# A change to a kernel

A Trainium2 kernel in raw Bass. Each change is traced through the code before it is run; then its result is given, and at the end why.

## The inputs

From the reference program:

~~~python
D_MODEL = 1024
BATCH = 1
SEQ = 256
DEPTH = 2
MLA_HEADS = 8
MLA_Q_RANK = 256
MLA_KV_RANK = 128
MLA_NOPE = 64
MLA_ROPE = 32
MLA_V = 64
MOBA_HEADS = 8
MOBA_HEAD_DIM = 64
MOBA_BLOCK = 256
MOBA_TOPK = 3
MOBA_Q_CHUNK = 32
RET_HEADS = 4
RET_QK_DIM = 64
RET_V_DIM = 128
RET_CHUNK = 128
RET_THETA = 10000.0
ROPE_THETA = 500000.0
PARTIAL_ROPE_DIV = 4
ATTN_Q_BLOCK = 128
D_FF = 4 * D_MODEL
NORM_EPS = 1e-6
GN_EPS = 1e-5
NEG_INF = -1e30
MOBA_W = MOBA_HEADS * MOBA_HEAD_DIM
RET_QK_W = RET_HEADS * RET_QK_DIM
RET_V_W = RET_HEADS * RET_V_DIM
MLA_OUT_W = MLA_HEADS * MLA_V
IN_SPLIT_SIZES = (MLA_Q_RANK, MLA_KV_RANK, MLA_ROPE,
                  MOBA_W, MOBA_W, MOBA_W,
                  RET_QK_W, RET_QK_W, RET_V_W, RET_V_W,
                  D_MODEL, D_MODEL, D_MODEL)
IN_COLS = sum(IN_SPLIT_SIZES)
IN_SPLIT_IDX = tuple(int(i) for i in np.cumsum(IN_SPLIT_SIZES)[:-1])
GRID_W = 64
PLE_DIM = 256
EPS = 1e-6
GLA_HEADS = 4
GLA_DK = 128
GLA_DV = 256
def setup_inputs(seed=0):
    out = dict(first_inputs(seed))
    for name, value in second_inputs(seed + 1).items():
        if name != "x":
            out[name + "_2"] = value
    return out
def setup_inputs(seed=0):
    import zlib
    import numpy as np
    out = dict(_drawn_inputs(seed))
    spreads = {}
    factors = {'mla_q_norm': 8.0,
     'mla_kv_norm': 5.047,
     'ret_gn_w': 3.911,
     'ret_gn_b': 3.734,
     'g_q_norm_2': 8.0,
     'g_k_norm_2': 8.0}
    for name, (base, spread) in spreads.items():
        noise = np.random.default_rng([zlib.crc32(name.encode()), seed]).standard_normal(out[name].shape)
        drawn = base * np.exp(spread * noise) if base else spread * noise
        out[name] = __import__('jax').numpy.asarray(drawn.astype(out[name].dtype))
    for name, factor in factors.items():
        out[name] = (out[name] * factor).astype(out[name].dtype)
    return out
~~~

## The kernel

This version passes the check below. Parts that the changes do not touch are left out, as marked.

~~~python
from contextlib import ExitStack
import numpy as np
import concourse.bass as bass
from concourse import mybir
F32 = mybir.dt.float32
F32R = mybir.dt.float32r
ALU = mybir.AluOpType
ACT = mybir.ActivationFunctionType
AX = mybir.AxisListType
P = 128
TOK = 256
NT = TOK // P
# ... lines 13 to 25 left out
GLA_H, GLA_K, GLA_V, GLA_R, GLA_CHUNK = 4, 128, 256, 16, 64
# ... lines 27 to 79 left out
RING = 4
# ... lines 81 to 84 left out
    def __init__(self, ln, name, weight, tag, k_tiles, col, n, to=0):
        self.ln, self.name, self.weight, self.tag, self.k_tiles = ln, name, weight, tag, k_tiles
        self.col, self.n, self.to = col, n, to
# ... lines 88 to 107 left out
    up = [Chunk(ln, "up", "w_mlp_up", "f", KD, c, COLS, 4 * (c // COLS)) for c in range(0, D_FF, COLS)]
# ... lines 109 to 131 left out
SIGNALS = {
# ... lines 133 to 185 left out
    'low_by_dve'          : [552, 0, 0],
# ... lines 187 to 192 left out
class Plan:
    def __init__(self):
        self.unit, self.base, self.size = [], [], []
        for ln in range(BLOCKS):
            made = units_first(ln) if ln < LAYERS else units_second(ln)
            self.base.append(len(self.unit))
            self.size.append(len(made))
            self.unit += made
        self.n = len(self.unit)
        assert self.n % RING == 0
        self.chunks, uses = [], [0, 0]
        for u, (c, j) in enumerate(self.unit):
            if c not in self.chunks:
                c.first = u
                c.pair = 1 - self.unit[u - 1][0].pair if u else 0
# ... lines 208 to 213 left out
        self.early = {self.base[-1] + i: i for i in range(RING)}
        self.low, made = [], {"low_by_pool": 0, "low_by_dve": 0}
        for c, j in self.unit:
            by = "low_by_pool" if c.name == "up" and c.to >= 8 else "low_by_dve"
            made[by] += 1
            self.low.append((by, made[by]))
    def by_rows(self, c, j):
        return j < 2 and c.ln >= LAYERS and (c.tag in ("f", "g") or c.tag == "x" and c.ln > LAYERS)
    def part(self, ring, u, early=None):
        c = self.unit[u][0]
        tiles, slot = (early, self.early[u]) if early is not None and u in self.early else (ring, u % RING)
        return tiles[:, slot, 0:min(2, c.k_tiles), 0:c.n]
    def before(self, u):
        return u - 2 * RING if u - RING in self.early else u - RING
    def chunk(self, ln, name, to):
        return next(c for c in self.chunks if c.ln == ln and c.name == name and c.to == to)
class Stream:
    def __init__(self, plan, unit, follow):
        self.plan, self.unit, self.follow, self.u, self.ln = plan, unit, follow, 0, 0
    def to(self, n):
        while self.u < self.plan.base[self.ln] + n:
            self.unit(self.u)
            for delay, step in self.follow:
                c = self.plan.ends.get(self.u - delay)
                if c is not None:
                    step(c)
            self.u += 1
# ... lines 241 to 244 left out
        self.ln = ln
class Counts:
    def __init__(self, sems, sent):
        self.sems, self.sent, self.seen, self.own = sems, sent, {}, {}
    def at(self, name, value):
        assert value > 0, (name, value)
        return self.sems[name], value
    def dma(self, name, n):
        return self.at(name, 16 * n)
    def next(self, name, n=1):
        self.skip(name, n)
        return self.at(name, self.seen[name])
    def skip(self, name, n):
        self.seen[name] = self.seen.get(name, 0) + n
    def up(self, name, count=1):
# ... lines 260 to 266 stand in the diff
    return ap.unsqueeze(axis).broadcast_to(shape[:axis] + [count] + shape[axis:])
HALVES = [[(g, t) for t in range(NT)] for g in range(2)]
class Banks:
    def __init__(self):
        self.given, self.uses, self.turn = {}, [0] * 4, 0
    def get(self, key, among=(0, 1, 2, 3)):
        if key not in self.given:
            b = among[self.turn % len(among)]
            self.turn += 1
            self.given[key] = (b, self.uses[b])
            self.uses[b] += 1
        return self.given[key]
# ... lines 279 to 283 left out
def x_gain(ln):
    return 8 * ln if ln < LAYERS else 32 + 8 * (ln - LAYERS)
# ... lines 286 to 289 left out
def build(nc, io, totals, sent):
    ctx = ExitStack()
    with ctx:
        def sb(name, shape, dt=F32):
            return ctx.enter_context(nc.sbuf_tensor(name, shape, dt))
        sb("edge", [P, (nc.sbuf_base + 31) // 32 * -32 % LINE // 4])
        raw = sb("raw", [P, RING, 2, COLS])
        hi = sb("hi", [P, RING, 2, COLS], F32R)
        lo = sb("lo", [P, RING, 2, COLS], F32R)
# ... lines 299 to 310 left out
        hT = [nc.alloc_sbuf_tensor_at(f"hT{i}", [P, 32, TOK], F32R, offset=big + n * 32 * TOK * 4)
              for n, i in enumerate("hl")]
# ... lines 313 to 316 left out
        def at(name, kib, shape, dt=F32, base=arena):
            return nc.alloc_sbuf_tensor_at(name, shape, dt, offset=base + int(kib * 1024))
# ... lines 319 to 341 left out
        hi_early = at("hi_early", 32, [P, RING, 2, COLS], F32R, base=big)
        lo_early = at("lo_early", 48, [P, RING, 2, COLS], F32R, base=big)
        acc = ctx.enter_context(nc.psum_tensor("acc", [P, 4, COLS], F32))
        mix = ctx.enter_context(nc.psum_tensor("mix", [P, 4, COLS], F32))
# ... lines 346 to 351 left out
        def stationary(tag, k):
            if tag in ("x", "m", "f", "g") or (tag, k // 4) in (("gla", 1), ("attn", 0)):
                return [a[:, k, :] for a in xT]
            if tag == "h":
                return [a[:, k, :] for a in hT]
            if tag == "moba":
                return [a[:, k, :] for a in mobaT]
            if tag == "ret":
                return [a[:, k, :] for a in retT]
            at_k = {"lat": k, "kv": 2, "mla": k, "pe": k, "gla": k, "attn": k - 4}[tag]
            return [a[:, at_k, :] for a in oT]
        ident = cst("ident")
        sems = {name: ctx.enter_context(nc.semaphore(name)) for name in [*totals, *ONCE]}
        L = Layout()
        L.acc, L.attn, L.attnT, L.banks, L.const, L.cst, L.gains = acc, attn, attnT, Banks(), const, cst, gains
        L.hi, L.ident, L.kT, L.kd, L.km, L.ks, L.lo = hi, ident, kT, kd, km, ks, lo
        L.mix, L.params, L.pe_rows, L.plan, L.prob, L.probT, L.proj = mix, params, pe_rows, Plan(), prob, probT, proj
        L.qT, L.qd, L.raT, L.raw, L.seenT, L.sems, L.small = qT, qd, raT, raw, seenT, sems, small
        L.soft, L.states, L.tmp, L.vm, L.x, L.y = soft, states, tmp, vm, x, y
        L.junk, L.gain_rows, L.gain_cols, L.embed, L.ple_gate, L.stationary = junk, gain_rows, gain_cols, embed, ple_gate, stationary
        L.ra_rows = ra_rows
        L.gated, L.xT = gated, xT
        L.hi_early, L.lo_early = hi_early, lo_early
        block = ctx.enter_context(nc.Block())
        @block.tensor
        def _(pe):
            tensor_program(nc, pe, Counts(sems, sent), L)
        @block.sync
        def _(sp):
            sync_program(nc, sp, Counts(sems, sent), L, io)
        @block.gpsimd
        def _(pool):
            gpsimd_program(nc, pool, Counts(sems, sent), L)
        @block.scalar
        def _(act):
            scalar_program(nc, act, Counts(sems, sent), L, io)
        @block.vector
        def _(dve):
            vector_program(nc, dve, Counts(sems, sent), L)
KV_BANKS = (((0, 0), (0, 2)), ((0, 1), (1, 3)), ((1, 2),), ((1, 1),))
PLAIN_TURNS, DECAY_UNITS = 12, (3, 5)
INTER_PAIRS = (((0, 1), (1, 0)), ((2, 0), (1, 1)), ((2, 1), (3, 0)))
MLA_START, BEHIND_TURNS = 20, 1
MLA_UNITS = [1, 2, 2, 1, 2, 1, 1, 2, 1, 0]
# ... lines 396 to 401 stand in the diff
    def fill(key, products, among=(0, 1, 2, 3)):
        b, use = L.banks.get((ln, *key), among)
        if use:
            pe.wait_ge(*n.at(f"bank{b}_drained", use))
# ... lines 406 to 414 stand in the diff
                for t in range(NT):
                    yield nc.tensor.transpose(L.mix[0:width, b, i * TOK + t * P:i * TOK + (t + 1) * P], rows(t, k), L.ident)
        fill(key, products, among)
    def turn_half(tag, g, rows, among=(0, 1, 2, 3)):
        for j in (2 * g, 2 * g + 1):
            turn((tag, j), rows, (2 * j, 2 * j + 1), among=among)
    x_tile = lambda t, k: L.x[:, t, k * P:(k + 1) * P]
    y_tile = lambda t, k: L.y[:, t, k * P:(k + 1) * P]
    def products(u, rows, tiles=(0, 1)):
        c, j = L.plan.unit[u]
        hi, lo = L.plan.part(L.hi, u, L.hi_early), L.plan.part(L.lo, u, L.lo_early)
# ... lines 426 to 430 left out
        for t in rows:
            key = (c.ln, "lat", 1) if c.tag == "kv" else (c.ln, c.tag, "rows", t, j) if L.plan.by_rows(c, j) else (c.ln, c.tag, j)
            if key not in turned:
                turned.add(key)
                emptied(key[1:])
        pe.wait_ge(*n.at("hi_ready", u + 1))
        pe.wait_ge(*n.at(*L.plan.low[u]))
        for part in tiles[:c.k_tiles]:
            k = 2 * j + part
            ah, al = L.stationary(c.tag, k)
            for t in rows:
                out = L.acc[:, 2 * c.pair + t, 0:c.n]
                for a, w in ((ah, hi), (ah, lo), (al, hi)):
                    last = nc.tensor.matmul(out, a[:, t * P:(t + 1) * P], w[:, part, :],
# ... lines 445 to 452 stand in the diff
            last = products(u, (0,))
            begun.add(u)
            if L.plan.unit[u][0].final == u:
                last.then_inc(*n.up("rows0_done"))
    def turn_rows(tag, t, rows):
        for j in range(2):
# ... lines 459 to 464 left out
    def scores_of_two(tag, h, product):
        two = [L.banks.get((ln, tag, "s", g), (0, 1, 2)) for g in (h, h + 1)]
        for b, use in two:
            if use:
                pe.wait_ge(*n.at(f"bank{b}_drained", use))
        for i in range(2):
            for g, (b, use) in zip((h, h + 1), two):
                last = product(b, g, i)
                if i:
                    last.then_inc(*n.up(f"bank{b}_filled"))
    def prob_turn(tag, h):
        pe.wait_ge(*n.next("prob_scaled"))
        def products(b):
            for i, c in enumerate((TOK, 0, P)):
                yield nc.tensor.transpose(L.mix[:, b, i * P:(i + 1) * P], L.prob[:, h % 2, c:c + P], L.ident)
        fill((tag, "t", h), products, (0, 1, 2))
    def context_of_two(tag, h, v):
        j, i = h // 4, h // 2 % 2
        b, use = L.banks.get((ln, tag, j), (3,))
        if i == 0 and use:
            pe.wait_ge(*n.at(f"bank{b}_drained", use))
# ... lines 486 to 490 left out
        if i == 1:
            last.then_inc(*n.up(f"bank{b}_filled"))
    def context(tag, h, v, dv, blocks, per):
        g, i = h // per, h % per
        b, use = L.banks.get((ln, tag, "o", g), (3,))
        if i == 0 and use:
            pe.wait_ge(*n.at(f"bank{b}_drained", use))
# ... lines 498 to 502 left out
        if i == per - 1:
            last.then_inc(*n.up(f"bank{b}_filled"))
# ... lines 505 to 526 left out
    def first_layer():
# ... lines 528 to 530 left out
        if ln == 0:
            s.to(6)
            pe.wait_ge(L.sems["gain_rows_loaded"], 16 * (len(GAIN_ROWS) - 1))
# ... lines 534 to 606 left out
    def second_layer():
# ... lines 608 to 628 left out
        pe.wait_ge(*n.dma("walpha_loaded", 8 * (ln - LAYERS + 1)))
# ... lines 630 to 648 left out
        def gla_head(h):
# ... lines 650 to 656 left out
            for first in (0, 2):
                two = [L.banks.get((ln, "gla", "kv", h, i)) for i in (first, first + 1)]
                for b, use in two:
                    pe.wait_ge(*n.at(f"bank{b}_drained", use))
                for m in range(len(KV_BANKS[first])):
                    for (b, use), pairs in zip(two, KV_BANKS[first:first + 2]):
# ... lines 663 to 665 left out
                        if m == len(pairs) - 1:
                            last.then_inc(*n.up(f"bank{b}_filled"))
# ... lines 668 to 694 left out
        for h in range(AQ_H + 2):
# ... lines 696 to 704 left out
            if h >= 2:
                g, i, kv = (h - 2) // 2, h % 2, (h - 2) // (AQ_H // AKV_H)
                b, use = L.banks.get((ln, "gqa", "o", g), (3,))
                emptied(("gqa", "t", h - 2))
                if i == 0 and use:
                    pe.wait_ge(*n.at(f"bank{b}_drained", use))
# ... lines 711 to 714 left out
                if i == 1:
                    last.then_inc(*n.up(f"bank{b}_filled"))
# ... lines 717 to 742 left out
        pe.wait_ge(*n.dma("pe_rows_loaded", ln - LAYERS + 1))
# ... lines 744 to 759 left out
        if ln + 1 < BLOCKS:
# ... lines 761 to 766 left out
            halved.add(s.u)
        s.to(160)
    def rest_of_rows(tag, u):
        first_rows(u + (3 if tag == "x" else 2))
        pe.wait_ge(*n.next("x_rows"))
        turn_rows(tag, 1, x_tile)
        first_rows(u + 4)
# ... lines 774 to 779 stand in the diff
    s = Stream(L.plan, unit, [(TURN, hidden_turn)])
    pe.wait_ge(L.sems["x0_loaded"], 16)
    turn(("x", 0), x_tile, (0, 1))
    pe.wait_ge(L.sems["x0_rest_loaded"], 16)
    turn(("x", 1), x_tile, (2, 3))
    n.skip("x_rows", NT)
    for ln in range(BLOCKS):
        s.enter(ln)
        if ln == LAYERS:
            pe.wait_ge(L.sems["const_loaded"], 32)
# ... lines 790 to 793 left out
def sync_program(nc, sp, n, L, io):
    def unit(u):
        c, j = L.plan.unit[u]
        slot = u % RING
        if u >= RING:
            sp.wait_ge(*n.at(*L.plan.low[u - RING]))
        w = io[c.weight][c.ln % LAYERS]
        if c.k_tiles == 1:
            src, dst = w[:, c.col:c.col + c.n], L.raw[:, slot, 0, 0:c.n]
        else:
            src = w[2 * j * P:(2 * j + 2) * P, c.col:c.col + c.n].rearrange("(k p) n -> p k n", p=P)
            dst = L.raw[:, slot, :, 0:c.n]
        sem, _ = n.up(f"raw{slot}_loaded")
        sp.dma_start(dst, src).then_inc(sem, 16)
    def gain(slot, row):
        if f"gain{slot}_loaded" in n.own:
            sp.wait_ge(*n.at(f"gain{slot}_free", n.own[f"gain{slot}_loaded"]))
        sem, _ = n.up(f"gain{slot}_loaded")
        sp.dma_start(L.gains[:, slot], row.partition_broadcast(P)).then_inc(sem, 16)
    def narrow(parts):
# ... lines 814 to 816 left out
        for row in parts:
            sem, _ = n.up("params_loaded")
            sp.dma_start(L.params[:, col:col + row.shape[-1]], row.partition_broadcast(P)).then_inc(sem, 16)
            col += row.shape[-1]
    s = Stream(L.plan, unit, [])
    for c, sem, units in ((slice(0, 256), "x0_loaded", 1), (slice(256, COLS), "x0_rest_loaded", 2), (slice(COLS, D), "x1_loaded", 4)):
        sp.dma_start(L.x[:, :, c], io["x"][0].rearrange("(t p) d -> p t d", p=P)[:, :, c]).then_inc(L.sems[sem], 16)
# ... lines 824 to 834 stand in the diff
        s.to(140)
    for ln in range(LAYERS, BLOCKS):
        layer = ln - LAYERS
        s.enter(ln)
        s.to(4)
        narrow([io["g_q_norm_2"][layer], io["g_k_norm_2"][layer]])
        sp.wait_ge(*n.at("tmp_free", layer + 1))
# ... lines 842 to 845 left out
        gain(0, io["g_mix_post_2"][layer])
        gain(2, io["g_ple_post_2"][layer])
        gain(1, io["g_ffn_post_2"][layer])
# ... lines 849 to 855 left out
    for t in range(NT):
        for g in range(2):
            sp.wait_ge(*n.next("x_rows"))
            c = slice(g * COLS, (g + 1) * COLS)
            sp.dma_start(out[:, t, c], L.x[:, t, c]).then_inc(L.sems["stored"], 16)
    sp.wait_ge(L.sems["stored"], 16 * 2 * NT)
X_ROWS_BEFORE_LAST = 4 * (1 + 2 * LAYERS + 3 * LAYERS - 1)
def gpsimd_program(nc, pool, n, L):
    for u in range(L.plan.n):
        if L.plan.low[u][0] == "low_by_pool":
            slot = u % RING
            pool.wait_ge(*n.dma(f"raw{slot}_loaded", u // RING + 1))
            pool.wait_ge(*n.at("hi_ready", u + 1))
            nc.gpsimd.tensor_tensor(L.lo[:, slot], L.raw[:, slot], L.hi[:, slot].bitcast(F32), ALU.subtract).then_inc(*n.up("low_by_pool"))
LOWS_AHEAD = 2
PLE_ROOT = -1024 / 27
def gain_col(L, tag, gain, k):
    at = gain + (k % 2 if tag == "gla" else k)
    return L.gain_cols[:, at:at + 1]
VAR, ROOT, NEWTON, MAXIMUM, SHIFT, SUMS, INVERSE, STATS, MOMENTS, PARTS, UNREAD = 0, 32, 64, 96, 100, 104, 120, 136, 184, 200, 204
LASTS = 136
PRE, PRE_F, VAR_X, POST, LATENT, VAR_L, PARTS_2, FINAL, SUM_2 = 208, 210, 212, 214, 216, 220, 224, 228, 230
Q_SCALE, VAR_G, ROOT_G = 232, 248, 136
NEWTON_2 = 256
HALVES_AHEAD = 3
def scalar_program(nc, act, n, L, io):
    ln = 0
    def high(u):
        slot = u % RING
        act.wait_ge(*n.dma(f"raw{slot}_loaded", u // RING + 1))
        if u in L.plan.early:
            out = next(c for c in L.plan.chunks if c.ln == BLOCKS - 2 and c.weight == "w_ffn_out_2" and c.to == COLS)
            act.wait_ge(*n.at("unit_used", out.final + 1))
        elif u >= RING:
            act.wait_ge(*n.at("unit_used", L.plan.before(u) + 1))
        nc.scalar.activation(L.plan.part(L.hi, u, L.hi_early), L.plan.part(L.raw, u), ACT.Copy).then_inc(*n.up("hi_ready"))
    def highs(end):
        for u in range(n.own.get("hi_ready", 0), min(end, L.plan.n)):
            high(u)
    def unit(u):
        highs(u + HALVES_AHEAD + 1)
    def filled(key):
        b, use = L.banks.get((ln, *key))
        act.wait_ge(*n.at(f"bank{b}_filled", use + 1))
        return b
    def empty(key, dst, width, rows=P):
        b = filled(key)
        nc.scalar.activation(dst, L.mix[0:rows, b, 0:width], ACT.Copy).then_inc(*n.up(f"bank{b}_drained"))
    def split(tag, j, tiles=2, gain=None, to=None):
        b = filled((tag, j))
        for i in range(tiles):
            dst = L.stationary(to or tag, 2 * j + i)[0]
            scale = 1.0 if gain is None else gain_col(L, tag, gain, 2 * j + i)
            last = nc.scalar.activation(dst, L.mix[:, b, i * TOK:(i + 1) * TOK], ACT.Copy if gain is None else ACT.Identity, scale=scale)
        last.then_inc(*n.up("half_ready"))
    def split_half(tag, g, gain=None):
        for j in (2 * g, 2 * g + 1):
            split(tag, j, gain=gain)
    def split_rows(tag, t, gain=None):
        for j in range(2):
# ... lines 916 to 918 left out
            else:
                for i in range(2):
                    last = nc.scalar.activation(L.xT[0][:, 2 * j + i, t * P:(t + 1) * P], L.mix[:, b, i * P:(i + 1) * P], ACT.Identity,
                                                scale=gain_col(L, tag, gain, 2 * j + i))
            last.then_inc(*n.up("half_ready"))
# ... lines 924 to 926 left out
    def square_of(c, t):
        if t == 0:
            act.wait_ge(*n.next("rows0_done"))
        else:
            act.wait_ge(*n.at("unit_used", c.final + 1))
        square(pair(c)[:, t], PARTS + c.to // COLS * 2 + t)
    def gated(c, t):
        if t == 0:
            act.wait_ge(*n.next("rows0_done"))
        else:
            act.wait_ge(*n.at("unit_used", c.final + 1))
# ... lines 938 to 944 left out
    def square(src, at, of=D):
# ... lines 946 to 949 left out
    def squares(rows, g, ready="x_rows", parts=PARTS):
        for t in range(NT):
            act.wait_ge(*n.next(ready))
            square(rows[:, t, g * COLS:(g + 1) * COLS], parts + 2 * g + t)
    def softmax_exp(tag, h, scale):
        act.wait_ge(*n.next("shift_ready"))
        g, i, s = h // 4, h % 4, h % 2
        for t, c, w in ((1, 0, TOK), (0, TOK, P)):
            p = L.prob[:, s, c:c + w]
            last = nc.scalar.activation(p, p, ACT.Exp, bias=L.small[:, SHIFT + 2 * s + 1 - t:SHIFT + 2 * s + 2 - t], scale=scale,
                                 accum_out=L.small[:, SUMS + 8 * g + 4 * t + i:SUMS + 8 * g + 4 * t + i + 1])
        last.then_inc(*n.up("prob_ready"))
    def softmax_heads(tag, heads, scale, units):
        for h in range(heads + 2):
            if h < heads:
                softmax_exp(tag, h, scale)
            if h == 6:
                split(tag, 0)
# ... lines 968 to 970 left out
    def pair(c):
        return L.acc[:, 2 * c.pair:2 * c.pair + 2, :]
    def after(c):
        if c.name == "gate" or c.name == "silu" and ln < LAYERS or c.name == "head":
            act.wait_ge(*n.at("unit_used", c.final + 1))
            for t in range(NT):
                last = nc.scalar.activation(L.proj[:, t, c.to:c.to + c.n], pair(c)[:, t, 0:c.n],
                                            ACT.Sigmoid if c.name == "gate" and ln < LAYERS and G_MOBA <= c.to < G_RET else ACT.Identity,
                                            scale=L.small[:, PRE + t:PRE + t + 1])
            last.then_inc(*n.up(f"pair{c.pair}_drained"))
        elif c.name == "q_up":
            act.wait_ge(*n.at("unit_used", c.final + 1))
            for t in range(NT):
                last = nc.scalar.activation(L.y[:, t, c.to:c.to + c.n], pair(c)[:, t, 0:c.n], ACT.Identity, scale=L.small[:, LATENT + t:LATENT + t + 1])
            last.then_inc(*n.up(f"pair{c.pair}_drained"))
        elif c.name == "kv_up":
            act.wait_ge(*n.at("unit_used", c.final + 1))
            for rows, cols in ((L.km[:, :, :, 0:NOPE], slice(0, NOPE)), (L.vm, slice(NOPE, NOPE + MLA_V))):
                for t in range(NT):
                    src = pair(c)[:, t].rearrange("p (h d) -> p h d", h=4)[:, :, cols]
                    last = nc.scalar.activation(rows[:, t, c.to:c.to + 4, :], src, ACT.Identity, scale=L.small[:, LATENT + NT + t:LATENT + NT + t + 1])
            last.then_inc(*n.up(f"pair{c.pair}_drained"))
        elif c.name == "silu":
            act.wait_ge(*n.at("unit_used", c.final + 1))
            for t in range(NT):
                last = nc.scalar.activation(L.proj[:, t, c.to:c.to + COLS], pair(c)[:, t], ACT.Silu, scale=L.small[:, PRE + t:PRE + t + 1])
            last.then_inc(*n.up(f"pair{c.pair}_drained"))
        elif c.name == "glu_gate":
            if c.to == 0:
                act.wait_ge(*n.next("scale_ready"))
            act.wait_ge(*n.at("unit_used", c.final + 1))
            slot = c.to // 4 % 2
            for t in range(NT):
                last = nc.scalar.activation(L.y[:, t, slot * COLS:slot * COLS + c.n], pair(c)[:, t, 0:c.n], ACT.Silu,
                                            scale=L.small[:, PRE_F + t:PRE_F + t + 1])
            last.then_inc(*n.up(f"pair{c.pair}_drained"))
        elif c.name == "normed" and c.weight == "w_ffn_out_2" and c.to == 0:
            act.wait_ge(*n.at("unit_used", c.final + 1))
            for t in range(NT):
                square(pair(c)[:, t], PARTS + t)
    def embedded(c):
        act.wait_ge(*n.at("unit_used", c.final + 1))
        nc.scalar.activation(L.embed[:, :, c.to:c.to + COLS], pair(c), ACT.Copy).then_inc(*n.up(f"pair{c.pair}_drained"))
# ... lines 1014 to 1022 left out
    def hidden(c):
        if c.name == "up" or c.name == "glu_up":
            for j in range(c.to // 2, (c.to + c.n // P) // 2):
                split("h", j)
    def open_next(final=False):
        nonlocal ln
        ln += 1
        split_half("x", 0, x_gain(ln))
        ln -= 1
        squares(L.x, 0)
        if final:
# ... lines 1034 to 1042 stand in the diff
        split("lat", 0, gain=72 + 2 * ln)
        split("lat", 1, 1, gain=76 + ln - 2)
        s.to(MLA_START)
        for j in range(4):
            empty(("mla", "q", j), L.qT[0:QK_D, 2 * j:2 * j + 2, :], 2 * TOK, QK_D)
        s.on(BEHIND_TURNS)
        softmax_heads("mla", MLA_H, QK_D ** -0.5, MLA_UNITS)
        empty(("ret", "q", 0), L.qT[:, 0:2, :], 2 * TOK)
        split("mla", 1)
# ... lines 1052 to 1056 left out
        split("moba", 1)
        if ln == LAYERS - 1:
            act.wait_ge(*n.at("consts_used", 1))
            act.dma_start(L.const[:, P:CONST_COLS[1]], io["const_second"][:, P:]).then_inc(L.sems["const_loaded"], 16)
# ... lines 1061 to 1067 left out
        split_half("ret", 0)
        s.to(66)
        split_half("m", 0)
        s.to(70)
        split_half("m", 1)
        s.to(75)
        split_half("f", 0, f_gain(ln))
        squares(L.x, 0)
        s.to(77)
        squares(L.x, 1)
        s.to(78)
        split_half("f", 1, f_gain(ln))
# ... lines 1080 to 1082 left out
    def second_layer():
        nonlocal ln
        if ln == LAYERS:
            s.to(1)
            squares(L.x, 1)
            s.to(2)
            split_half("x", 1, x_gain(ln))
            squares(L.x, 1, "scaled_rows", PARTS_2)
        else:
            s.to(1)
            split_rows("x", 1, x_gain(ln))
            squares(L.x, 0)
            s.to(2)
            split_half("x", 1, x_gain(ln))
            squares(L.x, 1)
# ... lines 1098 to 1103 left out
        for d in range(2):
            for t in range(NT):
                b = filled(("gla", "z", d, t))
                nc.scalar.activation(L.soft[d][:, t, :], L.mix[:, b, :], ACT.Abs).then_inc(*n.up("magnitude"))
            act.wait_ge(*n.next("magnitude", NT))
            nc.scalar.activation(L.soft[d][:, :, :], L.soft[d][:, :, :], ACT.Exp, scale=-1.0).then_inc(*n.up("logarithm"))
# ... lines 1110 to 1114 left out
        for d in range(2):
            if d:
                act.wait_ge(*n.next("decayed"))
            for j in range(2):
                b = filled(("gla", "cum", d, j))
                nc.scalar.activation(L.qd[:, 2 * j:2 * j + 2, :], L.mix[:, b, :], ACT.Exp)
                nc.scalar.activation(L.kd[:, 2 * j:2 * j + 2, :], L.mix[:, b, :], ACT.Exp, scale=-1.0)
                nc.scalar.activation(L.small[:, LASTS + 16 * d + 8 * j:LASTS + 16 * d + 8 * j + 8],
                                     L.mix[:, b, (0 if d else GLA_CHUNK - 1):2 * TOK:GLA_CHUNK], ACT.Exp).then_inc(*n.up(f"bank{b}_drained"))
            for t in range(NT):
                b = filled(("gla", "rest", d, t))
                nc.scalar.activation(L.ks[:, d, t, :], L.mix[:, b, :], ACT.Exp).then_inc(*n.up(f"bank{b}_drained"))
# ... lines 1127 to 1140 left out
        for var, _, r in keys:
# ... lines 1142 to 1144 left out
        for _, inv, r in keys:
            nc.scalar.activation(r, r, ACT.Identity, scale=L.small[:, inv:inv + 1]).then_inc(*n.up("keys_scaled"))
# ... lines 1147 to 1150 left out
        for h in range(AQ_H + 2):
            if h < AQ_H:
                act.wait_ge(*n.next("shift_ready"))
                b, use = L.banks.get((ln, "gqa", "s", h))
                for t in range(NT):
                    last = nc.scalar.activation(L.attn[:, h % 2, t, :], L.mix[:, b, t * TOK:(t + 1) * TOK], ACT.Exp,
                                                bias=L.small[:, SHIFT + 2 * (h % 2) + t:SHIFT + 2 * (h % 2) + t + 1],
                                                scale=L.small[:, Q_SCALE + 2 * h + t:Q_SCALE + 2 * h + t + 1],
                                                accum_out=L.small[:, SUMS + 4 * (h // 2) + 2 * t + h % 2:SUMS + 4 * (h // 2) + 2 * t + h % 2 + 1])
                last.then_inc(*n.up(f"bank{b}_drained"))
# ... lines 1161 to 1168 left out
            else:
# ... lines 1170 to 1174 left out
                if h in (2, 5):
                    split_half("gla", h // 3, gla_gain(ln))
# ... lines 1177 to 1180 left out
        split_half("attn", 1)
# ... lines 1182 to 1184 left out
        split_half("m", 0)
        s.to(74)
        split_half("m", 1)
        s.to(76)
        split("pe", 0)
# ... lines 1190 to 1206 left out
        squares(L.x, 0)
        s.to(83)
        split_half("f", 1, f_gain(ln))
        squares(L.x, 1)
# ... lines 1211 to 1225 left out
        split_half("g", 1)
# ... lines 1227 to 1245 left out
        if ln + 1 < BLOCKS:
            ln += 1
            split_rows("x", 0, x_gain(ln))
            ln -= 1
            gated(b, 1)
            s.to(160)
            gated_square(a, 1)
        else:
            gated(b, 1)
# ... lines 1255 to 1260 stand in the diff
    act.dma_start(L.gain_rows[row:row + rows, :], gain_source(io, name)).then_inc(L.sems["attn_gain_loaded"], 16)
    act.wait_ge(L.sems["junk_clear"], 1)
# ... lines 1263 to 1274 stand in the diff
        first_layer() if ln < LAYERS else second_layer()
def vector_program(nc, dve, n, L):
    v = nc.vector
    ln = 0
    mix, small, proj, y, x = L.mix, L.small, L.proj, L.y, L.x
    def col(at, w=1):
# ... lines 1281 to 1286 left out
    def low(u):
        if u < L.plan.n and L.plan.low[u][0] == "low_by_dve":
            slot = u % RING
            dve.wait_ge(*n.dma(f"raw{slot}_loaded", u // RING + 1))
            dve.wait_ge(*n.at("hi_ready", u + 1))
            raw, hi, lo = L.plan.part(L.raw, u), L.plan.part(L.hi, u, L.hi_early), L.plan.part(L.lo, u, L.lo_early)
            v.tensor_tensor(lo, raw, hi.bitcast(F32), ALU.subtract).then_inc(*n.up("low_by_dve"))
    lows_made = 2
    def lows(end):
        nonlocal lows_made
        for u in range(lows_made, min(end, L.plan.n)):
            low(u)
        lows_made = max(lows_made, end)
    def unit(u):
        lows(u + LOWS_AHEAD + 1)
    def filled(key):
        b, use = L.banks.get((ln, *key))
        dve.wait_ge(*n.at(f"bank{b}_filled", use + 1))
        return b
    def drain(ins, key):
        b, use = L.banks.get((ln, *key))
        ins.then_inc(*n.up(f"bank{b}_drained"))
        dve.wait_ge(*n.at(f"bank{b}_drained", use + 1))
    def empty(key, dst, width, rows=P):
        b = filled(key)
        drain(v.tensor_copy(dst, mix[0:rows, b, 0:width]), key)
    def split(tag, j, tiles=2, gain=None):
        b, use = L.banks.get((ln, tag, j))
        dve.wait_ge(*n.next("half_ready"))
        for i in range(tiles):
            hi, lo = L.stationary(tag, 2 * j + i)
            src = mix[:, b, i * TOK:(i + 1) * TOK]
            if gain is None:
                last = v.tensor_tensor(lo, src, hi.bitcast(F32), ALU.subtract)
            else:
                last = v.scalar_tensor_tensor(out=lo, in0=src, scalar=gain_col(L, tag, gain, 2 * j + i),
                                              in1=hi.bitcast(F32), op0=ALU.mult, op1=ALU.subtract)
        last.then_inc(*n.up(f"bank{b}_drained"))
    def split_half(tag, g, gain=None):
        for j in (2 * g, 2 * g + 1):
            split(tag, j, gain=gain)
    def split_rows(tag, t, gain=None):
        for j in range(2):
            b, use = L.banks.get((ln, tag, "rows", t, j))
            dve.wait_ge(*n.next("half_ready"))
            if gain is None:
                hi, lo = (a[:, 2 * j:2 * j + 2, t * P:(t + 1) * P] for a in L.xT)
                last = v.tensor_tensor(lo, mix[:, b, 0:TOK].rearrange("p (k c) -> p k c", k=2), hi.bitcast(F32), ALU.subtract)
            else:
                for i in range(2):
                    hi, lo = (a[:, 2 * j + i, t * P:(t + 1) * P] for a in L.xT)
                    last = v.scalar_tensor_tensor(out=lo, in0=mix[:, b, i * P:(i + 1) * P], scalar=gain_col(L, tag, gain, 2 * j + i),
                                                  in1=hi.bitcast(F32), op0=ALU.mult, op1=ALU.subtract)
            last.then_inc(*n.up(f"bank{b}_drained"))
    def inverse_root(var, out, width, halfway=None):
        r, va, a = col(out, width), col(var, width), col(NEWTON, width)
        b = col(NEWTON_2, width)
        link(v.tensor_scalar(r.bitcast(I32), va.bitcast(I32), -0.5, 0x5F3759DF, ALU.mult, ALU.add))
        link(v.tensor_tensor(a, r, r, ALU.mult))
        link(v.scalar_tensor_tensor(out=a, in0=a, scalar=0.375 ** 0.5, in1=va, op0=ALU.mult, op1=ALU.mult))
        link(v.scalar_tensor_tensor(out=b, in0=a, scalar=-10 / 3 * 0.375 ** 0.5, in1=a, op0=ALU.add, op1=ALU.mult))
        link(v.scalar_tensor_tensor(out=r, in0=b, scalar=1.875, in1=r, op0=ALU.add, op1=ALU.mult))
# ... lines 1349 to 1372 left out
    def norm_of_rows(out):
        dve.wait_ge(*n.next("squared", 2 * NT))
        mean_of_parts()
        inverse_root(VAR_X, out, NT)
    def gain_landed(slot):
        dve.wait_ge(*n.dma(f"gain{slot}_loaded", n.own.get(f"gain{slot}_free", 0) + 1))
# ... lines 1379 to 1381 left out
    def add_row(t):
        v.scalar_tensor_tensor(out=x[:, t, :], in0=y[:, t, :], scalar=col(POST + t), in1=x[:, t, :], op0=ALU.mult, op1=ALU.add).then_inc(*n.up("x_rows", 2))
# ... lines 1384 to 1418 left out
    def softmax_shift(tag, h, scale):
# ... lines 1420 to 1422 left out
        key = (tag, "s", h)
        b = filled(key)
        for i, c, w in ((0, 0, TOK), (1, TOK, P)):
            last = v.tensor_tensor_reduce(out=L.prob[:, s, c:c + w], in0=mix[:, b, c:c + w], in1=L.cst("causal")[:, c:c + w],
                                   scale=1.0, scalar=-3e38, op0=ALU.add, op1=ALU.max, accum_out=col(MAXIMUM + 2 * s + i))
        drain(last, key)
        v.tensor_scalar(col(SHIFT + 2 * s, 2), col(MAXIMUM + 2 * s, 2), -scale, None, ALU.mult).then_inc(*n.up("shift_ready"))
# ... lines 1430 to 1449 left out
    def drained(ins, c):
        name = f"pair{c.pair}_drained"
        ins.then_inc(*n.up(name))
        dve.wait_ge(*n.at(name, c.turn + 1))
    def scaled(dst, c, scale, of=lambda a: a):
# ... lines 1455 to 1457 left out
    def read_out(c):
        if c.name in ("gate", "head", "plain", "ple", "q_up", "kv_up", "silu", "glu_gate") or c.name == "normed" and (c.weight == "w_out_2" or c.to):
            return
        dve.wait_ge(*n.at("unit_used", c.final + 1))
        if c.name == "ra":
            two = lambda a: a[:, 0:2 * GLA_R].rearrange("p (d r) -> p d r", d=2)
            scaled(lambda t: L.ra_rows[:, t, :].rearrange("p (d t r) -> p d t r", d=2, t=NT)[:, :, t, 0:GLA_R], c, PRE, two)
            drained(scaled(lambda t: proj[:, t, c.to:c.to + BESIDE_RA], c, PRE, lambda a: a[:, 2 * GLA_R:]), c)
        elif c.name == "p":
            drained(scaled(lambda t: proj[:, t, c.to:c.to + c.n], c, PRE), c)
        elif c.name.startswith("branch"):
# ... lines 1469 to 1475 left out
            drained(v.tensor_tensor(proj[:, :, g:g + COLS], proj[:, :, g:g + COLS], pair(c), ALU.mult), c)
            if c.name not in ("branch_mla", "branch_gla"):
                into = (G_MLA if ln < LAYERS else at2(G_A)) + c.to
                m = proj[:, :, into:into + COLS]
                link(v.tensor_tensor(m, m, proj[:, :, g:g + COLS], ALU.add))
            if c.name in ("branch_moba", "branch_attn"):
                tell("rows_ready")
        elif c.name == "residual":
            for t in range(NT):
                r = x[:, t, c.to:c.to + COLS]
                link(v.tensor_tensor(r, r, pair(c)[:, t], ALU.add), "x_rows")
# ... lines 1487 to 1493 left out
        elif c.name == "up":
# ... lines 1495 to 1497 left out
            drained(last, c)
            r = y[:, :, slot * COLS:(slot + 1) * COLS]
            v.tensor_tensor(r, r, r, ALU.mult).then_inc(*n.up("rows_ready"))
        elif c.name == "glu_up":
# ... lines 1502 to 1507 left out
            drained(last, c)
            tell("rows_ready")
    def hidden(c):
        if c.name == "up" or c.name == "glu_up":
            for j in range(c.to // 2, (c.to + c.n // P) // 2):
                split("h", j)
    def retention_out(step):
        o = y[:, :, COLS:2 * COLS]
        oh = [(t, h, y[:, t, COLS + h * RET_V:COLS + (h + 1) * RET_V]) for t in range(NT) for h in range(RET_H)]
        if step == 0:
            for i, (t, h, r) in enumerate(oh):
                last = v.bn_stats(col(STATS + 6 * i, 6), r)
            link(last)
        elif step == 1:
# ... lines 1522 to 1524 left out
            link(v.tensor_scalar(col(VAR, 8), small[:, MOMENTS + 1:MOMENTS + 16:2], GN_EPS, None, ALU.add))
            inverse_root(VAR, ROOT, 8)
        elif step == 2:
            for i, (t, h, r) in enumerate(oh):
                last = v.tensor_scalar(r, r, col(MOMENTS + 2 * i), col(ROOT + i), ALU.subtract, ALU.mult)
# ... lines 1530 to 1532 left out
        elif step == 4:
            link(v.tensor_tensor(o, o, spread(L.params[:, COLS:2 * COLS], 1, NT), ALU.add))
# ... lines 1535 to 1546 left out
    def open_next(final=False):
        nonlocal ln
        ln += 1
        split_half("x", 0, x_gain(ln))
        ln -= 1
        if final:
            gain_landed(2)
# ... lines 1554 to 1562 stand in the diff
            drain(v.tensor_copy(L.gain_cols[:, first:N_GAIN_ROWS], mix[:, b, first:N_GAIN_ROWS]), ("gain_cols", 1))
            link(v.tensor_tensor(L.gain_cols[:, 32:40], L.gain_cols[:, 32:40], L.gain_cols[:, 64:72], ALU.mult))
            dve.sem_inc(L.sems["gain_cols_ready"], 1)
        tell("rows_ready")
        if ln == 0:
            dve.wait_ge(L.sems["const_loaded"], 16)
        for i, (a, w) in enumerate(((CQ, MLA_Q), (CKV, MLA_KV))):
# ... lines 1570 to 1575 left out
        split("lat", 0, gain=72 + 2 * ln)
        split("lat", 1, 1, gain=76 + ln - 2)
# ... lines 1578 to 1600 left out
        split("mla", 1)
        for h in range(RET_H + 1):
            if h < RET_H:
                key = ("ret", "s", h)
                b = filled(key)
# ... lines 1606 to 1609 left out
            if h in (2, 4):
                g = h // 2 - 1
                key = ("ret", "o", g)
                b = filled(key)
# ... lines 1614 to 1619 left out
        split("moba", 1)
        dve.wait_ge(*n.dma("params_loaded", 2 * (ln + 1)))
        for step, u in enumerate(RET_OUT):
# ... lines 1623 to 1625 left out
        split_half("ret", 0)
        s.to(66)
        split_half("m", 0)
        s.to(70)
        split_half("m", 1)
        s.to(75)
        split_half("f", 0, f_gain(ln))
        s.to(77)
        norm_of_rows(PRE_F)
        s.to(78)
        split_half("f", 1, f_gain(ln))
# ... lines 1637 to 1639 left out
    def gla_states(h):
        for d in range(2):
            for i in range(3):
# ... lines 1643 to 1650 left out
                else:
                    ins = v.scalar_tensor_tensor(out=L.states[:, d, i, :], in0=L.states[:, d, i - 1, :],
# ... lines 1653 to 1659 left out
        at = GLA_V + 512 * kind
# ... lines 1661 to 1665 left out
        for out, table, gain in zip(turns(kind), (c, sn, c, sn), (first, first, second, second)):
# ... lines 1667 to 1688 left out
    def gla_roots():
        link(v.tensor_scalar(col(VAR_G, 8), col(VAR_G, 8), NORM_EPS, None, ALU.add))
        inverse_root(VAR_G, ROOT_G, 8)
        b, use = L.banks.get((ln, "gla", "o", GLA_H - 1))
        dve.wait_ge(*n.at(f"bank{b}_drained", use + 1))
# ... lines 1694 to 1722 left out
    def second_layer():
# ... lines 1724 to 1770 left out
        for j in range(2):
            b, use = L.banks.get((ln, "gla", "q", j))
            dve.wait_ge(*n.at(f"bank{b}_drained", use + 1))
        for d in range(2):
            s.on(1)
            heads = slice(GLA_H * d, GLA_H * (d + 1))
            b, use = L.banks.get((ln, "gla", "cum", d, 1))
            dve.wait_ge(*n.at(f"bank{b}_drained", use + 1))
# ... lines 1779 to 1781 left out
            for t in range(NT):
                b, use = L.banks.get((ln, "gla", "rest", d, t))
                dve.wait_ge(*n.at(f"bank{b}_drained", use + 1))
            link(v.tensor_tensor(L.ks[:, d], L.ks[:, d], proj[:, :, GK:GK + COLS], ALU.mult))
            s.on(DECAY_UNITS[d] - 2)
        for h in range(GLA_H):
# ... lines 1788 to 1798 left out
            if h == 0:
                dve.wait_ge(*n.dma("params_loaded", 2 * LAYERS + 2 * (ln - LAYERS + 1)))
# ... lines 1801 to 1900 left out
        split_half("f", 1, f_gain(ln))
        s.to(86)
        norm_of_rows(PRE_F)
# ... lines 1904 to 1927 left out
        split_half("g", 1)
# ... lines 1929 to 1945 left out
        if ln + 1 < BLOCKS:
# ... lines 1947 to 1951 left out
            split_rows("x", 0, x_gain(ln))
# ... lines 1953 to 1956 left out
        else:
# ... lines 1958 to 1961 left out
            gated(b, 1)
            tell(f"pair{b.pair}_drained")
            gated_with_gain(b, 1)
            tell("gain2_free")
            dve.wait_ge(*n.next("squared", 2))
            mean_of_rows(1)
            inverse_root_of_rows(1)
# ... lines 1969 to 1980 stand in the diff
    tell("x_rows", 2 * NT)
    s = Stream(L.plan, unit, [(EVAC, read_out), (TURN, hidden)])
    for ln in range(BLOCKS):
        s.enter(ln)
        first_layer() if ln < LAYERS else second_layer()
INPUTS = ['x', 'attn_norm', 'w_in', 'mla_q_norm', 'mla_kv_norm', 'mla_w_q_up', 'mla_w_kv_up', 'ret_gn_w', 'ret_gn_b',
 'w_branch_mla', 'w_branch_moba', 'w_branch_ret', 'w_out', 'mlp_norm', 'w_mlp_up', 'w_mlp_down', 'final_norm',
# ... lines 1988 to 2003 left out
~~~

## The check

Each version is built for the chip and then run in the instruction-level simulator with its race detector on. The run must end, and the outputs must be finite and agree with the reference within bounds. A version can fail by a data race, a semaphore race, a deadlock, NaN or inf, wrong values, a read of memory that it has not written, or a refusal by the build. The simulator fills memory that was never written with NaN and refuses most reads of bytes that still belong to an earlier tile. The race detector takes semaphore waits and drains, with what follows from them, as order. Queue order serves between TensorE's matmuls and transposes, except in the row-tile case below; on another engine it does not order a compute instruction's write after an earlier compute instruction's read, whatever the distance. It also counts as data races, when nothing orders them, two engines on one PSUM bank and 32-partition quadrant, reads included; two matmuls from different row tiles of one tiling mode into one bank and quadrant; and two Pool instructions in which different Q7 cores both read or both write the same 16 partitions, the cores being counted from each operand's start partition. A wait on an engine's compute instruction covers its earlier compute instructions. Most reads of SBUF or PSUM bytes last written under another tensor's name are refused, padding included.

## Change 1, to the kernel above

~~~diff
--- before.py
+++ after.py
@@ -260,7 +260,8 @@
         self.own[name] = self.own.get(name, 0) + count
         self.sent[name][0] += count
         return self.sems[name], count
-ONCE = ["x0_loaded", "x0_rest_loaded", "attn_gain_loaded", "x1_loaded", "ident_loaded", "const_loaded", "junk_clear", "stored", "gain_rows_loaded", "gain_cols_ready"]
+ONCE = ["x0_loaded", "x0_rest_loaded", "attn_gain_loaded", "x1_loaded", "ident_loaded", "const_loaded", "junk_clear", "stored", "gain_rows_loaded", "gain_cols_ready", "ones_ready", "ones_free",
+        "first_highs"]
 EVAC, TURN = 1, 3
 def spread(ap, axis, count):
     shape = list(ap.shape)
@@ -396,6 +397,7 @@
 RET_UNITS = [0, 1, 1, 1, 0]
 MOBA_UNITS = [1, 1, 1, 1, 1, 1, 1, 1, 1, 1]
 RET_OUT, RET_TURN = (49, 50, 52, 53, 54, 55), 58
+BUSY = 9
 def tensor_program(nc, pe, n, L):
     ln = 0
     turned = set()
@@ -406,9 +408,11 @@
         for last in products(b):
             pass
         last.then_inc(*n.up(f"bank{b}_filled"))
+    def drained(key):
+        b, use = L.banks.get((ln, *key))
+        return n.at(f"bank{b}_drained", use + 1)
     def emptied(key):
-        b, use = L.banks.get((ln, *key))
-        pe.wait_ge(*n.at(f"bank{b}_drained", use + 1))
+        pe.wait_ge(*drained(key))
     def turn(key, rows, tiles, width=P, among=(0, 1, 2, 3)):
         def products(b):
             for i, k in enumerate(tiles):
@@ -445,8 +449,40 @@
                                             start=(k == 0 and a is ah and w is hi),
                                             stop=(k == c.k_tiles - 1 and a is al))
         return last
+    def first_unit():
+        c, j = L.plan.unit[0]
+        hi, lo = L.plan.part(L.hi, 0), L.plan.part(L.lo, 0)
+        turned.add((0, "x", 0))
+        for rest, w, ready in ((0, hi, ((L.sems["first_highs"], 2), n.at("half_ready", 1))), (0, lo, (n.at(*L.plan.low[0]),)),
+                               (1, hi, (drained(("x", 0)),))):
+            for part in range(2):
+                a = L.stationary("x", part)[rest]
+                if part < len(ready):
+                    pe.wait_ge(*ready[part])
+                if w is hi and rest == 0 and part == 1:
+                    pe.wait_ge(*n.at("hi_ready", 1))
+                for t in range(NT):
+                    last = nc.tensor.matmul(L.acc[:, t, 0:c.n], a[:, t * P:(t + 1) * P], w[:, part, :],
+                                            start=(part == 0 and rest == 0 and w is hi), stop=False)
+        last.then_inc(*n.up("unit_used"))
+    def second_unit():
+        c, j = L.plan.unit[1]
+        hi, lo = L.plan.part(L.hi, 1), L.plan.part(L.lo, 1)
+        turned.add((0, "x", 1))
+        pe.wait_ge(*n.at("half_ready", 2))
+        for rest, w, ready in ((0, hi, n.at("hi_ready", 2)), (1, hi, drained(("x", 1))), (0, lo, n.at(*L.plan.low[1]))):
+            pe.wait_ge(*ready)
+            for part in range(2):
+                a = L.stationary("x", 2 + part)[rest]
+                for t in range(NT):
+                    last = nc.tensor.matmul(L.acc[:, t, 0:c.n], a[:, t * P:(t + 1) * P], w[:, part, :], start=False, stop=False)
+        last.then_inc(*n.up("unit_used"))
     begun, halved = set(), set()
     def unit(u):
+        if u == 0:
+            return first_unit()
+        if u == 1:
+            return second_unit()
         products(u, (1,) if u in begun else (0, 1), (1,) if u in halved else (0, 1)).then_inc(*n.up("unit_used"))
     def first_rows(end):
         for u in range(max([s.u, *(v + 1 for v in begun)]), L.plan.base[ln] + end):
@@ -774,6 +810,10 @@
         s.to(u + 2)
         pe.wait_ge(*n.next("x_rows", NT))
         turn_half(tag, 1, x_tile)
+    pe.wait_ge(L.sems["ones_ready"], 1)
+    for _ in range(BUSY):
+        last = nc.tensor.matmul(L.acc[:, 3, :], L.hi[:, RING - 1, 0, 0:P], L.hi[:, RING - 1, 0, :], start=True, stop=True)
+    last.then_inc(L.sems["ones_free"], 1)
     pe.wait_ge(L.sems["ident_loaded"], 16)
     pe.wait_ge(L.sems["attn_gain_loaded"], 16)
     turn_gains(0, GAIN_ROWS[0][2])
@@ -824,11 +864,12 @@
         s.to(units)
     for name, row, rows in GAIN_ROWS[1:]:
         sp.dma_start(L.gain_rows[row:row + rows, :], gain_source(io, name)).then_inc(L.sems["gain_rows_loaded"], 16)
+    s.to(8)
     sp.dma_start(L.const[:, P:CONST_COLS[0]], io["const_first"][:, P:]).then_inc(L.sems["const_loaded"], 16)
     for ln in range(LAYERS):
         if ln:
             s.enter(ln)
-        s.to(4)
+        s.to(4 if ln else 12)
         narrow([io[w][ln] for w in ("ret_gn_w", "ret_gn_b")])
         if ln == 1:
             gain(2, io["final_norm"])
@@ -1034,9 +1075,15 @@
             squares(L.x, 0, "scaled_rows", PARTS_2)
     def first_layer():
         s.to(1)
+        if ln == 0:
+            act.wait_ge(L.sems["x1_loaded"], 16)
+            squares(L.x, 0)
+            split_half("x", 1, x_gain(ln))
+            s.to(2)
         squares(L.x, 1)
-        s.to(2)
-        split_half("x", 1, x_gain(ln))
+        if ln:
+            s.to(2)
+            split_half("x", 1, x_gain(ln))
         s.to(10)
         if ln == 0:
             act.wait_ge(L.sems["gain_cols_ready"], 2)
@@ -1255,6 +1302,17 @@
             gated_square(a, 1)
         gated_square(b, 1)
         s.to(160)
+    def first_highs():
+        act.wait_ge(*n.dma("raw0_loaded", 1))
+        b = None
+        for part in range(2):
+            last = nc.scalar.activation(L.plan.part(L.hi, 0)[:, part], L.plan.part(L.raw, 0)[:, part], ACT.Copy)
+            last.then_inc(L.sems["first_highs"], 1) if part == 0 else last.then_inc(*n.up("hi_ready"))
+            if b is None:
+                b = filled(("x", 0))
+            last = nc.scalar.activation(L.stationary("x", part)[0], L.mix[:, b, part * TOK:(part + 1) * TOK], ACT.Identity,
+                                        scale=gain_col(L, "x", x_gain(0), part))
+            last.then_inc(L.sems["first_highs"], 1) if part == 0 else last.then_inc(*n.up("half_ready"))
     s = Stream(L.plan, unit, [(EVAC, after), (TURN, hidden)])
     act.dma_start(L.ident, io["const_first"][:, 0:P]).then_inc(L.sems["ident_loaded"], 16)
     name, row, rows = GAIN_ROWS[0]
@@ -1263,12 +1321,9 @@
     nc.scalar.activation(L.small[:, UNREAD:UNREAD + 1], L.junk[:, 0:1], ACT.Copy).then_inc(*n.up("table_loaded"))
     act.wait_ge(*n.next("table_loaded"))
     act.wait_ge(L.sems["gain_cols_ready"], 1)
-    high(0)
-    split("x", 0, gain=x_gain(0))
+    first_highs()
     split("x", 1, gain=x_gain(0))
     high(1)
-    act.wait_ge(L.sems["x1_loaded"], 16)
-    squares(L.x, 0)
     high(2)
     for ln in range(BLOCKS):
         s.enter(ln)
@@ -1554,9 +1609,13 @@
             scale_rows(0)
     def first_layer():
         s.to(1)
-        norm_of_rows(PRE)
-        s.to(2)
+        if ln:
+            norm_of_rows(PRE)
+            s.to(2)
         split_half("x", 1, x_gain(ln))
+        if ln == 0:
+            s.to(4)
+            norm_of_rows(PRE)
         s.to(7)
         if ln == 0:
             first, b = GAIN_ROWS[0][2], filled(("gain_cols", 1))
@@ -1969,12 +2028,20 @@
             add_normed(1, 0)
             add_normed(1, 1)
             s.to(160)
+    def first_lows():
+        raw, hi, lo = (L.plan.part(a, 0) for a in (L.raw, L.hi, L.lo))
+        dve.wait_ge(*n.dma("raw0_loaded", 1))
+        for part, ready in enumerate(((L.sems["first_highs"], 1), n.at("hi_ready", 1))):
+            dve.wait_ge(*ready)
+            last = v.tensor_tensor(lo[:, part], raw[:, part], hi[:, part].bitcast(F32), ALU.subtract)
+        last.then_inc(*n.up("low_by_dve"))
+        split("x", 0, gain=x_gain(0))
+    v.memset(L.hi[:, RING - 1, 0, :].bitcast(F32), 1.0).then_inc(L.sems["ones_ready"], 1)
     v.memset(L.junk[:, 0:1], 0.0).then_inc(L.sems["junk_clear"], 1)
     b = filled(("gain_cols", 0))
     drain(v.tensor_copy(L.gain_cols[:, 0:GAIN_ROWS[0][2]], mix[:, b, 0:GAIN_ROWS[0][2]]), ("gain_cols", 0))
     dve.sem_inc(L.sems["gain_cols_ready"], 1)
-    low(0)
-    split("x", 0, gain=x_gain(0))
+    first_lows()
     split("x", 1, gain=x_gain(0))
     low(1)
     dve.wait_ge(L.sems["x1_loaded"], 16)
~~~

### Trace

1. The diff, hunk by hunk.
- `ONCE` gains `ones_ready`, `ones_free`, `first_highs`.
- `BUSY = 9`.
- `drained(key)` is split out of `emptied`; same wait value.
- `first_unit` and `second_unit` replace `products` for units 0 and 1: banks `acc[:, 0]`, `acc[:, 1]`, `hi`/`lo` slots 0 and 1, `xT` tiles 0 to 3.
- TensorE prologue: nine matmuls reading `L.hi[:, 3, 0, :]` into `acc[:, 3, :]`, after `ones_ready`, raising `ones_free`.
- Sync: `s.to(8)` before the `const` load, `s.to(12)` before `narrow` in layer 0.
- ScalarE `first_layer`: `x1_loaded` wait and `squares(L.x, 0)` move in; `split_half("x", 1)` comes earlier for `ln == 0`.
- ScalarE `first_highs` replaces `high(0)` and `split("x", 0)`.
- VectorE `first_layer`: `norm_of_rows(PRE)` moves behind `s.to(4)` for `ln == 0`.
- VectorE `first_lows` replaces `low(0)`; a new memset of `L.hi[:, 3, 0, :]` as F32 raises `ones_ready`.

2. The new operand. The memset writes `hi[:, 3, 0, :]` under the name `hi`, and `pe.wait_ge(L.sems["ones_ready"], 1)` orders the matmul reads after it. The operands are [128, 128] and [128, COLS] float32r; `acc` of shape [P, 4, COLS] and `mix` fill eight banks at COLS = 512, so the output is exactly one bank. Each has `start=True, stop=True`. Is memory written through `bitcast(F32)` accepted as a float32r matmul operand? The Trainium skill does not say; this stays open as a possible refusal.

3. Who writes slot 3 next? `RING - 1` = 3, so unit 3. ScalarE's prologue runs `first_highs`, `high(1)`, `high(2)`. In `first_layer`, `s.to(1)` calls `unit(0)`, which calls `highs(0 + 3 + 1)`, with `hi_ready` at 3, so `high(3)` runs. It writes `L.plan.part(L.hi, 3, ...)` = `hi[:, 3, 0:min(2, k_tiles), 0:c.n]`, overlapping the ones. Its waits: `raw3_loaded` >= 16; unit 3 is not in `early`, and `u >= RING` is false for 3, so no `unit_used` wait. `ones_free` is incremented once, and no added line waits on it.

4. Does that leave the write of `high(3)` unordered against the nine reads? Follow ScalarE's earlier waits. In `first_highs`, `b = filled(("x", 0))` runs `act.wait_ge(bank{b}_filled, use + 1)`. That increment sits on the last transpose of `turn(("x", 0), ...)`, issued on TensorE after the nine matmuls. The check states that a wait on an engine's compute instruction covers its earlier compute instructions, and the Trainium skill, "TensorE: Matmul & The Clock Gate", states that matmuls start and finish in program order. `high(3)` follows that wait on ScalarE's queue. The memset is ordered too: memset, `ones_ready`, TensorE, `bank_filled`, ScalarE. The unused `ones_free` costs nothing.

5. Bank `acc[:, 3]`. It belongs to pair 1, row 1. The next writer is TensorE with `start=True` at k = 0, in queue order, full 128-row tiles on both sides. Readers wait on `unit_used` of a later chunk, which covers the nine matmuls. The values are 128.0, finite.

6. `first_highs` counts. ScalarE order: A = `hi[:, 0, 0]` (`first_highs` 1), wait on `bank_filled`, B = `xT[0][:, 0]` (`first_highs` 2), C = `hi[:, 0, 1]` (`hi_ready` 1), D = `xT[0][:, 1]` (`half_ready` 1). `hi_ready` and `half_ready` totals are unchanged. Both increments of `first_highs` come from one engine; VectorE waits for 1, TensorE for 2. Value 1 can only come from A and value 2 needs both, so neither wait is ambiguous. The `gain_cols_ready` >= 1 wait precedes B's scale read.

7. `first_unit`, pass by pass, `c.pair` = 0.
- Pass (0, hi): part 0 waits `first_highs` 2, covering A and B; `start=True` on banks 0 and 1 separately. Part 1 waits `half_ready` 1 (D) and `hi_ready` 1 (C), and writes the same columns with `start=False`, so it adds.
- Pass (0, lo): waits `low_by_dve` 1, raised by the second subtraction of `first_lows`, covering the first.
- Pass (1, hi): waits `drained(("x", 0))`, raised by the last instruction of VectorE's `split("x", 0)`, which writes `xT[1]` tiles 0 and 1.
All three products per tile are present, as in `products`. The waits at lines 426 to 430 are left out; pair 0 is at its first use here.

8. `first_lows`. Part 0 reads `raw` after `raw0_loaded` 16 and `hi[:, 0, 0]` after `first_highs` 1; part 1 after `hi_ready` 1. Does VectorE meet ScalarE on the `mix` bank of ("x", 0)? The subtractions touch SBUF only; `split("x", 0)` waits `n.next("half_ready")` = 1, raised by D, ScalarE's last read of that bank. Both SBUF inputs start at partition 0.

9. `second_unit`. `half_ready` 2 covers `xT[0]` tiles 2 and 3, `hi_ready` 2 covers slot 1, `drained(("x", 1))` covers `xT[1]`, `low_by_dve` 2 covers `lo` slot 1. `stop=False` matches a chunk that continues over tiles 4 to 7 in units 4 and 5; `units_first` is left out.

10. Deadlock from the reorders? ScalarE `ln == 0`: `high(3)`, `squares(L.x, 0)`, `split_half("x", 1)` needing TensorE's turns, `s.to(2)` giving `high(4)` (needs `unit_used` 1, `raw0_loaded` 32, which needs `low_by_dve` 1), `squares(L.x, 1)`. VectorE: `s.to(1)` makes `low(2)`, then `split_half("x", 1)` (`half_ready` 3, 4), then `s.to(4)` makes `low(3)` to `low(6)` with `LOWS_AHEAD` 2. `low(6)` needs `hi_ready` 7. ScalarE makes `high(5)`, `high(6)` inside `s.to(10)`, needing `unit_used` 2 and 3. Unit 2 needs `low(2)`, issued earlier. All four `squared` increments precede `s.to(10)`, so `norm_of_rows(PRE)` completes. With `EVAC` 1, `read_out` of the chunk ending at unit 5 comes at u = 6, after the norm.

11. Is ScalarE's read of `PRE` still ordered? `after` reads `small[:, PRE + t]` for `gate`/`silu` chunks after `unit_used` >= `c.final + 1`. The norm now sits between `low(6)` and `low(7)`; any chunk ending at unit 7 or later needs `low(7)`, which follows the linked norm on VectorE. The first chunk is evacuated by VectorE if named "p"; the chunk list is left out.

12. Sync. `s.to(8)` waits `low(3)`, `s.to(12)` waits `low(7)`. VectorE waits `const_loaded` 16 after `s.to(7)`, i.e. after `low(9)`, which needs `raw1_loaded` 48 from unit 9, issued after the `const` load and needing `low(5)`. Gain rows load before `s.to(8)`. TensorE lines 528 to 530 are left out; no printed wait forms a cycle.

13. Weighing. No printed line shows a certain fault. The riskiest new access is `high(3)` overwriting `hi[:, 3, 0]` that the nine matmuls read, with `ones_free` never waited on; `b = filled(("x", 0))` in `first_highs` closes it. What remains is a possible refusal of the F32-written float32r operand (step 2). The forecast is a pass.

Verdict before the run: it passes the check (chance of passing: 69 in 100).

### Result

The version passed the check.

## Why change 1 passed

A near version failed with a data race:

~~~text
PsumBankConflict: PSUM bank conflict (core 0): DVE READ(mix) and the earlier Activation READ(mix) both use PSUM bank 5, partitions 0-31, and nothing orders them: the earlier instruction is Activation instruction #7 and engine DVE is only synchronized with Activation instructions through #5.
Prior Instruction I-12321 : ACT Activation out=[dt.float32r@xTh_set+256:[[2048, 128], [1, 256]]] in=[dt.float32@mix_set+768:[[2048, 128], [1, 256]], 0, dt.float32@gain_cols_set+1:[[84, 128], [1, 1]], 0] func=ActivationFunctionType.Identity  update:S[half_ready]++1
[cut]
~~~

From that version to this one (the hunks that bear on the fault; 2 others are left out):

~~~diff
--- before.py
+++ after.py
@@ -2032,14 +2032,9 @@
         raw, hi, lo = (L.plan.part(a, 0) for a in (L.raw, L.hi, L.lo))
         dve.wait_ge(*n.dma("raw0_loaded", 1))
-        b, use = L.banks.get((ln, "x", 0))
-        for part in range(2):
-            dve.wait_ge(*((L.sems["first_highs"], 1) if part == 0 else n.at("hi_ready", 1)))
+        for part, ready in enumerate(((L.sems["first_highs"], 1), n.at("hi_ready", 1))):
+            dve.wait_ge(*ready)
             last = v.tensor_tensor(lo[:, part], raw[:, part], hi[:, part].bitcast(F32), ALU.subtract)
-            last.then_inc(L.sems["first_lows"], 1) if part == 0 else last.then_inc(*n.up("low_by_dve"))
-            dve.wait_ge(*((L.sems["first_highs"], 2) if part == 0 else n.next("half_ready")))
-            high, rest = L.stationary("x", part)
-            last = v.scalar_tensor_tensor(out=rest, in0=mix[:, b, part * TOK:(part + 1) * TOK], scalar=gain_col(L, "x", x_gain(0), part),
-                                          in1=high.bitcast(F32), op0=ALU.mult, op1=ALU.subtract)
-            last.then_inc(L.sems["first_lows"], 1) if part == 0 else last.then_inc(*n.up(f"bank{b}_drained"))
+        last.then_inc(*n.up("low_by_dve"))
+        split("x", 0, gain=x_gain(0))
     v.memset(L.hi[:, RING - 1, 0, :].bitcast(F32), 1.0).then_inc(L.sems["ones_ready"], 1)
     v.memset(L.junk[:, 0:1], 0.0).then_inc(L.sems["junk_clear"], 1)
~~~

The tightest place was the `mix` bank that holds ("x", 0). `first_highs` reads it twice on ScalarE, once per `part`, and VectorE must read the same bank to form the low halves. The check counts two engines on one PSUM bank and quadrant, when nothing orders them, as a race, reads included. The Trainium skill, "PSUM — Partial Sum Buffer", states the same for the chip: a ScalarE read against a VectorE read collides even at disjoint columns, so message and page agree.

In the near version VectorE read `mix[:, b, 0:TOK]` after only `first_highs` 2, raised by ScalarE's part-0 read. ScalarE's part-1 read of `mix[:, b, TOK:2 * TOK]` was still unordered. The message names that prior instruction: it writes `xTh_set+256`, reads `gain_cols_set+1` and raises `half_ready`; VectorE was synchronised through #5, not #7. The VectorE instruction is not named; it is likely the part-0 `scalar_tensor_tensor`.

In this version `first_lows` touches only `raw`, `hi` and `lo` in SBUF, then calls `split("x", 0, gain=x_gain(0))`, whose `dve.wait_ge(*n.next("half_ready"))` waits for 1, raised by ScalarE's last read of the bank. The overwrite of the ones by `high(3)` is ordered by `b = filled(("x", 0))`, so the unwaited `ones_free` is harmless. Behaviour on the chip: not run.

The trace in hindsight. Step 8 decided it: `half_ready` 1 keeps VectorE off the bank until ScalarE's last read; step 4 closed the `high(3)` overwrite. Steps 10 to 12 are off by one: `unit(u)` calls `lows(u + LOWS_AHEAD + 1)`, which ends at `low(u + 2)`, so `s.to(4)` makes `low(3)` to `low(5)`, not `low(6)`, and the norm sits between `low(5)` and `low(6)`. Likewise `s.to(7)` ends at `low(8)`, not `low(9)`, which needs `raw0_loaded` 48 from unit 8, issued after the `const` load and needing `low(4)`. The conclusions of these steps stand with the corrected numbers. Step 13 ranked `high(3)` riskiest, whereas the near version broke at the bank of step 8. The result settles step 2's doubt for the build and simulator: the memset through `bitcast(F32)` is accepted as a float32r operand; the chip is not run. Resting on left-out lines or a guess: step 2 (COLS = 512 inferred), step 7 (the waits in `products`), steps 9 and 10 (`units_first`), step 11 (the chunk list and the name "p"), step 12 (TensorE's opening of `first_layer`).

To carry over. When a PSUM evacuation shared by ScalarE and VectorE is split into finer parts, check that each read by the one engine is ordered with every read by the other of that bank and quadrant, as when the second engine's first read waits on the first engine's last, not only with the read of the same columns.
